# A change to a kernel

A Trainium2 kernel in Tile for eight cores. Each change is traced through the code before it is run; then its result is given, and at the end why.

## The inputs

From the reference program:

~~~python
D_MODEL = 1024
BATCH = 1
SEQ = 1024
DEPTH = 1
EPS = 1e-6
SSM_WIDTH = 512
SSM_GROUP = 16
SSM_GROUPS = SSM_WIDTH // SSM_GROUP
SSM_STATE = 64
DT_MIN = 1e-3
DT_MAX = 1e-1
NSA_HEADS = 8
NSA_KV_HEADS = 2
GQA_RATIO = NSA_HEADS // NSA_KV_HEADS
HEAD_DIM = 64
NSA_WIDTH = NSA_HEADS * HEAD_DIM
KV_WIDTH = NSA_KV_HEADS * HEAD_DIM
CMP_LEN = 32
CMP_STRIDE = 16
CMP_HIDDEN = 256
SLC_LEN = 64
N_SEL = 16
N_LOCAL = 2
WINDOW = 512
Q_BLOCK = 128
BIG = 1e4
REL_BUCKETS = 32
REL_MAX_DIST = 128
D_FF = -(-8 * D_MODEL // (3 * 256)) * 256
IN_SIZES = [SSM_WIDTH, NSA_WIDTH] + [KV_WIDTH] * 6 + [3 * NSA_HEADS, 2 * D_MODEL]
IN_COLS = sum(IN_SIZES)
IN_SPLITS = [int(v) for v in np.cumsum(IN_SIZES)[:-1]]
kernel_name = "hybrid_s5_nsa_gated_block"
~~~

The reference program's inputs, by name, type and shape, before any split over the cores:

~~~text
x: bfloat16 [1, 1024, 1024]
norm_mix_g: bfloat16 [1, 1024]
w_in: bfloat16 [1, 1024, 3864]
ssm_a_re: bfloat16 [1, 32, 64]
ssm_a_im: bfloat16 [1, 32, 64]
ssm_log_dt: bfloat16 [1, 32]
ssm_b_re: bfloat16 [1, 32, 64, 16]
ssm_b_im: bfloat16 [1, 32, 64, 16]
ssm_c_re: bfloat16 [1, 32, 16, 64]
ssm_c_im: bfloat16 [1, 32, 16, 64]
ssm_d: bfloat16 [1, 512]
ssm_w_glu: bfloat16 [1, 512, 512]
w_up_ssm: bfloat16 [1, 512, 1024]
cmp_pos_k: bfloat16 [1, 32, 64]
cmp_pos_v: bfloat16 [1, 32, 64]
cmp_w1_k: bfloat16 [1, 2048, 256]
cmp_w2_k: bfloat16 [1, 256, 64]
cmp_w1_v: bfloat16 [1, 2048, 256]
cmp_w2_v: bfloat16 [1, 256, 64]
rel_bias: bfloat16 [32, 8]
w_up_nsa: bfloat16 [1, 512, 1024]
w_out: bfloat16 [1, 1024, 1024]
norm_ffn_g: bfloat16 [1, 1024]
w_ffn_gate: bfloat16 [1, 1024, 2816]
w_ffn_up: bfloat16 [1, 1024, 2816]
w_ffn_down: bfloat16 [1, 2816, 1024]
norm_final_g: bfloat16 [1024]
~~~

## The kernel

This version passes the check below. Parts that the changes do not touch are left out, as marked.

~~~python
import math
import numpy as np
import ml_dtypes
import concourse.bass as bass
from concourse import mybir
BF = mybir.dt.bfloat16
F32 = mybir.dt.float32
AF = mybir.ActivationFunctionType
OP = mybir.AluOpType
AX = mybir.AxisListType
NEG = -1e30
TWO_PI = 2.0 * math.pi
# ... lines 13 to 48 left out
def kernel(tc, ins, outs):
    nc = tc.nc
    V, S, P, T, D = nc.vector, nc.scalar, nc.gpsimd, nc.tensor, nc.sync
# ... lines 52 to 77 left out
    d_f = nc.inline_tensor(f_cst, name="c_f32")
    with (
        tc.sbuf_pool(name="all", bufs=1) as kp,
        tc.tile_pool(name="dram", bufs=1, space=bass.MemoryType.DRAM) as dp,
        tc.psum_pool(name="psb", bufs=2) as pb,
        tc.psum_pool(name="pss", bufs=4) as pss,
    ):
        def big(nm):
            return pb.tile([128, 1024], F32, name=nm, tag="big")
        def sm(nm, dt=F32):
            return pss.tile([128, 512 if dt == F32 else 1024], dt, name=nm, tag="sm")
        plan = {"phase": 0.0, "tiles": []}
        def room(shape, dt, end, bufs=1):
# ... lines 91 to 101 left out
        def sb(shape, dt, nm, end=9, bufs=1):
            off, n = room(shape, dt, end, bufs)
            assert off is not None, (nm, n, plan["phase"])
            plan["tiles"].append((off, n, end))
            return kp.tile(shape, dt, name=nm, offset=off, tag="at_" + nm, bufs=bufs)
# ... lines 107 to 109 left out
        kk = sb([128, 8, 3, 128], BF, "kk")
        vv = sb([128, 8, 131], BF, "vv")
        qq = sb([128, 8, 128], BF, "qq")
        uq = sb([64, 8, 128], BF, "uq")
        hg = sb([128, 8, 64], BF, "hg")
# ... lines 115 to 117 left out
        with tc.collective(replica_groups=GROUPS, shared_outs=[t_[:] for t_ in (kk, vv, qq, uq, hg, z, oall, fin)], sems=8) as cc:
            sems = list(cc.sems)
            def exchange(dst, src, **pattern):
                sem = sems.pop(0)
                inc = cc.remote_dma_broadcast_einops(dst, src, remote_sem=sem, **pattern)
                cc.wait_inc(sem, inc, acquire=[dst])
            def a2a(dst, src, pattern):
                exchange(dst, src, rearrange=pattern)
            chain = []
            def bulk(out, in_, depth=2):
                d_ = D.dma_start(out=out, in_=in_)
                if len(chain) >= depth:
                    tc.add_manual_dep(d_.ins, chain[-depth].ins.name, mybir.DependencyInfo(mybir.DependencyClass.Sync, mybir.DependencyReason.DATA), reason="bulk chain")
                chain.append(d_)
            D.dma_start(out=x[:], in_=ins["x"][0])
            cstt = sb([128, 824], BF, "cstt")
            D.dma_start(out=cstt[:], in_=d_cst[:, :])
            ident = cstt[:, 0:128]
            jmat = cstt[:, 128:256]
            h4 = cstt[:, 256:384]
            mask = cstt[:, 384:512]
            adm = cstt[:, 512:640]
# ... lines 140 to 161 stand in the diff
            bim = ins["ssm_b_im"][0].rearrange("g p c -> p g c")
            P.dma_start(out=Bs[0:64], in_=bre)
# ... lines 164 to 187 stand in the diff
            S.activation(warm[:], mhalf[:], AF.Exp)
            def rstd_of(src, nm, junk):
                ss = sb([128, 1], F32, "ss_" + nm)
                S.activation(junk, src, AF.Square, accum_out=ss[:])
                ms = sb([128, 1], F32, "ms_" + nm)
                V.tensor_scalar(ms[:], ss[:], 1.0 / 1024, EPS, OP.mult, OP.add)
                r = sb([128, 1], F32, "r_" + nm)
                P.tensor_tensor(r[:], ms[:], mhalf[:], OP.pow)
                return r
            xn = sb([128, 1024], BF, "xn")
            r1 = rstd_of(x[:], "mix", xn[:])
            xv = x[:].rearrange("t (p k) -> t k p", k=8)
            gmb = gmix[:].unsqueeze(2).to_broadcast([128, 8, 128])
            psx = sm("ps_xT", BF)
            psv = psx[:].rearrange("p (k t) -> p k t", k=8)
# ... lines 203 to 209 stand in the diff
                V.tensor_tensor(prod[:, sl], psv[:, sl], gmb[:, sl], OP.mult)
                S.copy(hhi[:, sl], prod[:, sl])
                V.tensor_tensor(hlo[:, sl], prod[:, sl], hhi[:, sl], OP.subtract)
            r8 = sb([128, 1], F32, "r8")
            V.tensor_scalar(r8[:], r1[:], 0.125, None, OP.mult)
            wselt = sb([64, 4, 240], BF, "wselt", 2)
            D.dma_start(out=wselt[:], in_=d_w[0:64, :].rearrange("p (g c) -> p g c", g=4))
            w1bd = sb([128, 32, 128], BF, "w1bd", 3)
            P.memset(w1bd[0:64, :, 64:128], 0.0)
            P.memset(w1bd[64:128, :, 0:64], 0.0)
            for t, nm in enumerate(["cmp_w1_k", "cmp_w1_v"]):
                D.dma_start(out=w1bd[64 * t:64 * t + 64, :, 64 * t:64 * t + 64], in_=ins[nm][0].rearrange("(l d) h -> d l h", d=64))
            w2r = sb([128, 4, 64], BF, "w2r", 0)
            for t, nm in enumerate(["cmp_w2_k", "cmp_w2_v"]):
                D.dma_start(out=w2r[64 * t:64 * t + 64], in_=ins[nm][0].rearrange("(r h) d -> h r d", h=64))
            gsel = sb([128, 2], F32, "gsel", 0)
            d_gs = nc.inline_tensor(np.concatenate([np.tile(np.array([[1.0, 0.0]], np.float32), (4 * 128, 1)),
                                                    np.tile(np.array([[0.0, 1.0]], np.float32), (4 * 128, 1))]), name="c_gsel")
            pid = D.partition_id()
            D.dma_start(out=gsel[:], in_=d_gs[bass.ds(pid * 128, 128), :])
            wbr = []
            for t in range(4):
                t_ = sb([128, 8, 512], BF, "wbr%d" % t, 4)
                for h in range(2):
                    bulk(t_[:, 4 * h:4 * h + 4], wr[:, 4 * h:4 * h + 4, 1816 + 512 * t:1816 + 512 * t + 512])
                wbr.append(t_)
            wglu = sb([128, 4, 512], BF, "wglu", 5)
            bulk(wglu[:], ins["ssm_w_glu"][0].rearrange("(k p) n -> p k n", p=128))
            wus = sb([128, 4, 1024], BF, "wus", 5)
            wun = sb([128, 4, 1024], BF, "wun", 5)
            wout = sb([128, 8, 1024], BF, "wout", 5)
            for t_, nm, n in ((wus, "w_up_ssm", 4), (wun, "w_up_nsa", 4), (wout, "w_out", 8)):
                v_ = ins[nm][0].rearrange("(k p) n -> p k n", p=128)
# ... lines 243 to 245 left out
            wgr = ins["w_ffn_gate"][0].rearrange("(p k) n -> p k n", k=8)
            wur = ins["w_ffn_up"][0].rearrange("(p k) n -> p k n", k=8)
            wdr = ins["w_ffn_down"][0].rearrange("(m p) n -> p m n", p=128)
            def ffn_loads():
                for c in range(11):
                    if c not in wgu:
                        if room([128, 2, 8, 256], BF, 9)[0] is None:
                            return
                        wgu[c] = sb([128, 2, 8, 256], BF, "wgu%d" % c, 6.1)
                        bulk(wgu[c][:, 0], wgr[:, :, 256 * c:256 * c + 256])
                        bulk(wgu[c][:, 1], wur[:, :, 256 * c:256 * c + 256])
                for c in range(11):
                    if c not in wdt:
                        if room([128, 2, 1024], BF, 9)[0] is None:
# ... lines 260 to 265 stand in the diff
                for k in range(8):
                    if hl == 0:
                        T.matmul(pkv1[:, 0:512], h_[:, k], wkv[:, k, 0:512], start=(k == 0), stop=False, skip_group_check=True)
                        T.matmul(pkv2[:, 0:280], h_[:, k], wkv[:, k, 512:792], start=(k == 0), stop=False, skip_group_check=True)
                    else:
                        T.matmul(pkv1[:, 256:384], h_[:, k], wkv[:, k, 256:384], start=False, stop=(k == 7), skip_group_check=True)
                        T.matmul(pkv2[:, 0:128], h_[:, k], wkv[:, k, 512:640], start=False, stop=(k == 7), skip_group_check=True)
            kx = [sb([128, 2, 128], BF, "kx%d" % t, 0) for t in range(3)]
            for t, pp, o_ in ((0, pkv1, 256), (1, pkv2, 0)):
                src = pp[:, o_:o_ + 128].rearrange("p (g c) -> p g c", g=2)
                V.tensor_scalar(kx[t][:, :, 0:64], src, r1[:], None, OP.mult)
                V.scalar_tensor_tensor(kx[t][:, :, 64:128], src, r1[:], kx[t][:, :, 0:64], OP.mult, OP.subtract)
            S.activation(kx[2][:].rearrange("p g (t c) -> p t g c", t=2), pkv1[:, 0:256].rearrange("p (t g c) -> p t g c", t=2, g=2), AF.Copy, scale=r1[:])
            ksend = sb([128, 8, 3, 128], BF, "ksend", 0)
            for g in range(2):
# ... lines 281 to 284 left out
                e_ = V.tensor_copy if g == 0 else S.copy
# ... lines 286 to 288 left out
            for t, pp, o_ in ((0, pkv1, 384), (1, pkv2, 128)):
                src = pp[:, o_:o_ + 128].rearrange("p (g c) -> p g c", g=2).unsqueeze(2).to_broadcast([128, 2, 4, 64])
                dst = vsend[:, :, 64 * t:64 * t + 64].rearrange("p (g r) c -> p g r c", g=2)
# ... lines 292 to 311 left out
            S.copy(qsend[:, 4:8], psqv[:, 4:8])
            a2a(qq[:], qsend[:], "R p S f -> S p R f")
            pu = sm("ps_u")
            for k in range(8):
                T.matmul(pu[:], hhi[:, k], wu_[:, k], start=(k == 0), stop=(k == 7))
            ux = sb([128, 512], BF, "ux", 0)
            V.tensor_scalar(ux[:], pu[:], r1[:], None, OP.mult)
            psut = sm("ps_ut", BF)
            for h in range(8):
                T.transpose(psut[0:64, 128 * h:128 * h + 128], ux[:, 64 * h:64 * h + 64], ident)
            usend = sb([64, 8, 128], BF, "usend", 0)
            psutv = psut[0:64, :].rearrange("p (s t) -> p s t", s=8)
# ... lines 324 to 350 stand in the diff
                    return sb(shape, dt, nm, 2)
                psa = sm("ps_a", BF)
                T.transpose(psa[:, 0:4], A4[:, 0:128], ident[0:4, 0:4])
                T.transpose(psa[:, 4:8], A4[:, 128:256], ident[0:4, 0:4])
                T.transpose(psa[:, 64:128], CC[:, 0:128], ident[0:64, 0:64])
                T.transpose(psa[:, 128:192], CC[:, 128:256], ident[0:64, 0:64])
                T.transpose(psa[:, 192:224], post[:], ident[0:32, 0:32])
# ... lines 358 to 360 left out
                Cb = sf([128, 4, 16], "Cb")
                V.tensor_copy(Ca[:].rearrange("p g c -> p (g c)"), psa[:, 64:128])
                V.tensor_scalar(Ca[64:128].rearrange("p g c -> p (g c)"), psa[64:128, 64:128], -1.0, None, OP.mult)
                V.tensor_scalar(Cb[:].rearrange("p g c -> p (g c)"), psa[:, 128:192], -1.0, None, OP.mult)
# ... lines 365 to 371 stand in the diff
                    if add:
                        V.tensor_scalar(k_[:], src, add, MAGIC, OP.add, OP.add)
                        V.tensor_scalar(k_[:], k_[:], MAGIC, None, OP.subtract)
                        V.scalar_tensor_tensor(dst, src, add, k_[:], OP.add, OP.subtract)
                    else:
                        V.tensor_scalar(k_[:], src, MAGIC, None, OP.add)
                        V.tensor_scalar(k_[:], k_[:], MAGIC, None, OP.subtract)
                        V.tensor_tensor(dst, src, k_[:], OP.subtract)
                rnd.n = 0
                dt_ = sf([128, 4], "dt_")
                S.activation(dt_[:], ldt[:], AF.Exp)
# ... lines 383 to 386 left out
                V.tensor_scalar(ft[:], ft[:], 1.0 / TWO_PI, None, OP.mult)
                NA_ = 4 * 16
                tn = sf([128, 4, 16], "tn")
                V.tensor_tensor(tn[:], ft[:].unsqueeze(2).to_broadcast([128, 4, 16]), ncst.unsqueeze(1).to_broadcast([128, 4, 16]), OP.mult)
# ... lines 391 to 414 stand in the diff
                mg = sf([128, 4, 16], "mg")
                V.tensor_tensor(mg[:], xx[:].unsqueeze(2).to_broadcast([128, 4, 16]), ncst.unsqueeze(1).to_broadcast([128, 4, 16]), OP.mult)
                S.activation(mg[:], mg[:], AF.Exp)
                th = sf([128, 4], "th")
                S.activation(th[:], xx[:], AF.Tanh, scale=0.5)
                R_ = sf([128, 4, 16], "R_")
                I_ = sf([128, 4, 16], "I_")
                V.tensor_tensor(R_[:], mg[:], sn[:, 1].rearrange("p (g n) -> p g n", g=4), OP.mult)
                V.tensor_tensor(I_[:], mg[:], sn[:, 0].rearrange("p (g n) -> p g n", g=4), OP.mult)
                ex = mg[:, :, 8]
                em1 = sf([128, 4], "em1")
                V.scalar_tensor_tensor(em1[:], ex, 1.0, th[:], OP.add, OP.mult)
# ... lines 427 to 463 left out
                def cplx(eng, nm, i0, n, a_, b_2, op):
                    o = sf([128, 4, n, 16], nm, BF)
                    plan["phase"] += 0.01
                    u1 = sb([128, 4, n, 16], F32, nm + "_t1", plan["phase"])
                    u2 = sb([128, 4, n, 16], F32, nm + "_t2", plan["phase"])
                    sh = [128, 4, n, 16]
                    eng.tensor_tensor(u1[:], R_[:, :, i0:i0 + n].unsqueeze(3).to_broadcast(sh), a_[:].unsqueeze(2).to_broadcast(sh), OP.mult)
                    eng.tensor_tensor(u2[:], I_[:, :, i0:i0 + n].unsqueeze(3).to_broadcast(sh), b_2[:].unsqueeze(2).to_broadcast(sh), OP.mult)
                    eng.tensor_tensor(o[:], u1[:], u2[:], op)
                    return o
                PB = cplx(V, "PB", 7, 8, bs, bx, OP.add)
                PBx = cplx(V, "PBx", 7, 8, bx, bs, OP.subtract)
                CA = cplx(V, "CA", 0, 16, Ca, Cb, OP.add)
                CB = cplx(V, "CB", 8, 8, Cb, Ca, OP.subtract)
                psp = sm("ps_pt", BF)
                PT = sf([128, 8, 128], "PT", BF)
                for g in range(4):
# ... lines 481 to 499 stand in the diff
                uqf = uq[:].rearrange("p r t -> p (r t)")
                uqs = uqf.rearrange("p (j s) -> p s j", s=8)
                psU = sm("ps_U")
                for g in range(4):
# ... lines 504 to 507 left out
                S.copy(U[:].rearrange("p g j -> p (g j)"), psU[:])
                psX = big("ps_X")
# ... lines 510 to 528 left out
                for g in range(4):
                    o = psY[:, 128 * g:128 * g + 128]
                    T.matmul(o, U[:, g], MT[:, g], start=True, stop=False)
                    T.matmul(o, Gc[:, g, 0:128], CA[:, g, 8:16].rearrange("p n c -> p (n c)"), start=False, stop=False)
                    T.matmul(o, Gs[:, g, 0:128], CB[:, g].rearrange("p n c -> p (n c)"), start=False, stop=True)
                y32 = sf([128, 512], "y32")
                S.copy(y32[:], psY[:])
                y2 = sf([128, 512], "y2")
                V.tensor_tensor(y2[:], y32[:], y32[:], OP.mult)
                V.tensor_scalar(y2[:], y2[:], 0.044715, 1.0, OP.mult, OP.add)
                V.tensor_tensor(y2[:], y2[:], y32[:], OP.mult)
                S.activation(y2[:], y2[:], AF.Tanh, scale=math.sqrt(2.0 / math.pi))
                V.tensor_scalar(y32[:], y32[:], 0.5, None, OP.mult)
                zsend = sb([128, 8, 64], BF, "zsend", 4)
                for g in range(4):
                    V.scalar_tensor_tensor(zsend[:, :, 16 * g:16 * g + 16], y2[:, 128 * g:128 * g + 128].rearrange("p (t c) -> p t c", t=8), 1.0,
# ... lines 545 to 563 stand in the diff
            V.tensor_tensor(hy[:], hy[:], hx[:], OP.mult)
            S.activation(hy[:], hy[:], AF.Tanh, scale=math.sqrt(2.0 / math.pi))
            V.tensor_scalar(hx[:], hx[:], 0.5, None, OP.mult)
# ... lines 567 to 701 stand in the diff
                p_ = sm("pt_" + nm, BF)
                o = sb([128, 4, 128], BF, nm, 9)
                for k in range(4):
                    T.transpose(p_[:, 128 * k:128 * k + 128], src[:, 128 * k:128 * k + 128], ident)
# ... lines 706 to 708 left out
            pgl = sm("pgl")
            for m in range(4):
                for k in range(4):
                    T.matmul(pgl[:, 128 * m:128 * m + 128], wglu[:, k, 128 * m:128 * m + 128], zT[:, k], start=(k == 0), stop=(k == 3))
            gl = sb([128, 512], BF, "gl", 9)
            S.activation(gl[:], pgl[:], AF.Tanh, scale=0.5)
# ... lines 715 to 739 stand in the diff
                for k in range(8):
                    T.matmul(pw[:, 512 * n:512 * n + 512], tT[:, k], wout[:, k, 512 * n:512 * n + 512], start=(k == 0), stop=(k == 7))
                V.scalar_tensor_tensor(x1[:, 512 * n:512 * n + 512], pw[:, 512 * n:512 * n + 512], 0.5, x[:, 512 * n:512 * n + 512], OP.mult, OP.add)
            gffn = sb([128, 8], BF, "gffn")
            D.dma_start(out=gffn[:], in_=ins["norm_ffn_g"][0].rearrange("(p k) -> p k", k=8))
            gfin = sb([128, 1024], BF, "gfin", 9)
            D.dma_start(out=gfin[:], in_=bass.AP(ins["norm_final_g"], 0, [[0, 128], [1, 1024]]))
            r2 = rstd_of(x1[:], "ffn", xn[:])
# ... lines 748 to 751 left out
            ps2 = sm("ps_h2", BF)
# ... lines 753 to 791 left out
~~~

## The check

Each version is built for the chip and then run in the instruction-level simulator with its race detector on. The run must end, and the outputs must be finite and agree with the reference within bounds. A version can fail by a data race, a semaphore race, a deadlock, NaN or inf, wrong values, a read of memory that it has not written, or a refusal by the build. The simulator fills memory that was never written with NaN and refuses most reads of bytes that still belong to an earlier tile. Tile gives a tile its slot at its first write; tiles of one tag take their slots in the order in which the code first writes them, while other ready work may be reordered; a deadlock over slots is found when the kernel is built.

## Change 1, to the kernel above

~~~diff
--- before.py
+++ after.py
@@ -140,22 +140,23 @@
             selc = cstt[:, 640:824]
             gmix = sb([128, 8], BF, "gmix")
             D.dma_start(out=gmix[:], in_=ins["norm_mix_g"][0].rearrange("(p k) -> p k", k=8))
+            A4 = sb([4, 256], BF, "A4", 1)
+            for t, nm in enumerate(["ssm_a_re", "ssm_a_im"]):
+                S.dma_start(out=A4[:, 128 * t:128 * t + 128].rearrange("p (a n) -> p a n", a=2),
+                            in_=bass.AP(ins[nm], 0, [[64, 4], [0, 2], [1, 64]]))
+            CC = sb([64, 256], BF, "CC", 1)
+            P.dma_start(out=CC[:, 64:192].rearrange("p (a n) -> p a n", a=2), in_=bass.AP(ins["ssm_c_im"], 0, [[64, 64], [0, 2], [1, 64]]))
+            P.dma_start(out=CC[:].rearrange("p (a n) -> p a n", a=4)[:, 0:4:3], in_=bass.AP(ins["ssm_c_re"], 0, [[64, 64], [0, 2], [1, 64]]))
+            ldt = sb([128, 4], BF, "ldt", 1)
+            S.dma_start(out=ldt[:], in_=bass.AP(ins["ssm_log_dt"], 0, [[0, 128], [1, 4]]))
+            fct = sb([128, 147], F32, "fct", 1)
+            S.dma_start(out=fct[:], in_=d_f[:, :])
+            ncst = fct[:, 0:16]
+            jrow = fct[:, 16:144]
             wr = ins["w_in"][0].rearrange("(p k) n -> p k n", k=8)
             wkv = sb([128, 8, 792], BF, "wkv", 0)
-            D.dma_start(out=wkv[:, 0:4], in_=wr[:, 0:4, 1024:1816])
-            D.dma_start(out=wkv[:, 4:8], in_=wr[:, 4:8, 1024:1816])
-            fct = sb([128, 147], F32, "fct", 1)
-            D.dma_start(out=fct[:], in_=d_f[:, :])
-            ncst = fct[:, 0:16]
-            jrow = fct[:, 16:144]
-            A4 = sb([4, 256], BF, "A4", 1)
-            for t, nm in enumerate(["ssm_a_re", "ssm_a_im"]):
-                D.dma_start(out=A4[:, 128 * t:128 * t + 128].rearrange("p (a n) -> p a n", a=2),
-                            in_=bass.AP(ins[nm], 0, [[64, 4], [0, 2], [1, 64]]))
-            ldt = sb([128, 4], BF, "ldt", 1)
-            D.dma_start(out=ldt[:], in_=bass.AP(ins["ssm_log_dt"], 0, [[0, 128], [1, 4]]))
-            wq = sb([128, 8, 512], BF, "wq", 0)
-            D.dma_start(out=wq[:], in_=wr[:, :, 512:1024])
+            for k in range(0, 8, 2):
+                D.dma_start(out=wkv[:, k:k + 2], in_=wr[:, k:k + 2, 1024:1816])
             Bs = sb([128, 4, 16], BF, "Bs", 1)
             Bx = sb([128, 4, 16], BF, "Bx", 1)
             bre = ins["ssm_b_re"][0].rearrange("g p c -> p g c")
@@ -164,24 +165,23 @@
             P.dma_start(out=Bs[64:128], in_=bim)
             P.dma_start(out=Bx[0:64], in_=bim)
             P.dma_start(out=Bx[64:128], in_=bre)
-            CC = sb([64, 256], BF, "CC", 1)
-            cre = ins["ssm_c_re"][0].rearrange("g c p -> (g c) p")
-            cim = ins["ssm_c_im"][0].rearrange("g c p -> (g c) p")
-            D.dma_start(out=CC[:, 64:192].rearrange("p (a n) -> p a n", a=2), in_=bass.AP(ins["ssm_c_im"], 0, [[64, 64], [0, 2], [1, 64]]))
-            D.dma_start(out=CC[:].rearrange("p (a n) -> p a n", a=4)[:, 0:4:3], in_=bass.AP(ins["ssm_c_re"], 0, [[64, 64], [0, 2], [1, 64]]))
             tab = sb([33, 1], BF, "tab", 0)
             V.memset(tab[:], NEG)
-            D.dma_start(out=tab[0:32, :], in_=ins["rel_bias"][:, :])
+            S.dma_start(out=tab[0:32, :], in_=ins["rel_bias"][:, :])
             oht = sb([33, 752], BF, "oht", 0)
             D.dma_start(out=oht[:], in_=d_oh[:, :])
-            wu_ = sb([128, 8, 512], BF, "wu_", 0)
-            D.dma_start(out=wu_[:], in_=wr[:, :, 0:512])
+            wq = sb([128, 8, 512], BF, "wq", 0)
+            for k in range(0, 8, 4):
+                D.dma_start(out=wq[:, k:k + 4], in_=wr[:, k:k + 4, 512:1024])
             post = sb([32, 128], BF, "post", 1)
             D.dma_start(out=post[:, 0:64], in_=ins["cmp_pos_k"][0])
             D.dma_start(out=post[:, 64:128], in_=ins["cmp_pos_v"][0])
             dvec = sb([128, 4], BF, "dvec", 1)
             for b in range(8):
                 D.dma_start(out=dvec[16 * b:16 * b + 16, :], in_=ins["ssm_d"][0].rearrange("(g c) -> c g", g=4))
+            wu_ = sb([128, 8, 512], BF, "wu_", 0)
+            for k in range(0, 8, 4):
+                D.dma_start(out=wu_[:, k:k + 4], in_=wr[:, k:k + 4, 0:512])
             mhalf = sb([128, 1], F32, "mhalf")
             V.memset(mhalf[:], -0.5)
             warm = sb([128, 1], F32, "warm")
@@ -203,7 +203,7 @@
             for k in range(8):
                 T.transpose(psv[:, k], xv[:, k], ident)
             prod = sb([128, 8, 128], F32, "prod", 0)
-            hhi = sb([128, 8, 128], BF, "hhi", 0)
+            hhi = sb([128, 8, 128], BF, "hhi", 4)
             hlo = sb([128, 8, 128], BF, "hlo", 0)
             for hh in range(2):
                 sl = slice(4 * hh, 4 * hh + 4)
@@ -260,6 +260,21 @@
                             return
                         wdt[c] = sb([128, 2, 1024], BF, "wd%d" % c, 9)
                         bulk(wdt[c][:], wdr[:, 2 * c:2 * c + 2])
+            psr = big("ps_tab")
+            T.matmul(psr[0:1, 0:368], tab[:], oht[:, 0:368], start=True, stop=True)
+            T.matmul(psr[0:1, 512:896], tab[:], oht[:, 368:752], start=True, stop=True)
+            rows = sb([1, 752], BF, "rows", 0)
+            S.copy(rows[:, 0:368], psr[0:1, 0:368])
+            S.copy(rows[:, 368:752], psr[0:1, 512:896])
+            drow = dp.tile([1, 752], BF, name="drow")
+            P.dma_start(out=drow[:], in_=rows[:])
+            hk = sb([128, 256], BF, "hk", 4)
+            dra = drow[:]
+            P.dma_start(out=hk[:], in_=bass.AP(dra.tensor, dra.offset + 368, [[1, 128], [1, 256]]))
+            fz = sb([128, 128], BF, "fz", 4)
+            V.memset(fz[:], 0.0)
+            V.memset(fz[32:33, :], NEG)
+            P.dma_start(out=fz[0:16, :], in_=bass.AP(dra.tensor, dra.offset, [[16, 16], [1, 128]]))
             pkv1 = sm("ps_kv1")
             pkv2 = sm("ps_kv2")
             for hl, h_ in enumerate((hhi, hlo)):
@@ -324,27 +339,6 @@
             V.tensor_copy(usend[:, 0:4], psutv[:, 0:4])
             S.copy(usend[:, 4:8], psutv[:, 4:8])
             a2a(uq[:], usend[:], "R p S f -> S p R f")
-            psr = big("ps_tab")
-            T.matmul(psr[0:1, 0:368], tab[:], oht[:, 0:368], start=True, stop=True)
-            T.matmul(psr[0:1, 512:896], tab[:], oht[:, 368:752], start=True, stop=True)
-            rows = sb([1, 752], BF, "rows", 0)
-            S.copy(rows[:, 0:368], psr[0:1, 0:368])
-            S.copy(rows[:, 368:752], psr[0:1, 512:896])
-            drow = dp.tile([1, 752], BF, name="drow")
-            P.dma_start(out=drow[:], in_=rows[:])
-            hk = sb([128, 256], BF, "hk", 4)
-            dra = drow[:]
-            P.dma_start(out=hk[:], in_=bass.AP(dra.tensor, dra.offset + 368, [[1, 128], [1, 256]]))
-            fz = sb([128, 128], BF, "fz", 4)
-            V.memset(fz[:], 0.0)
-            V.memset(fz[32:33, :], NEG)
-            P.dma_start(out=fz[0:16, :], in_=bass.AP(dra.tensor, dra.offset, [[16, 16], [1, 128]]))
-            w2m = sb([128, 8, 192], BF, "w2m", 3)
-            V.memset(w2m[:], 0.0)
-            for g in range(2):
-                V.tensor_scalar(w2m[0:64, 4 * g:4 * g + 4, 0:64], w2r[0:64], gsel[0:64, g:g + 1], None, OP.mult)
-                V.tensor_scalar(w2m[0:64, 4 * g:4 * g + 4, 64:128], w2r[0:64], gsel[0:64, g:g + 1], None, OP.mult)
-                V.tensor_scalar(w2m[64:128, 4 * g:4 * g + 4, 128:192], w2r[64:128], gsel[64:128, g:g + 1], None, OP.mult)
             phase(1)
             if True:
                 def sf(shape, nm, dt=F32):
@@ -365,7 +359,7 @@
                 posT = sb([128, 32], BF, "posT", 3)
                 V.tensor_copy(posT[:], psa[:, 192:224])
                 are, aim = lam[:, 0:4], lam[:, 4:8]
-                def rnd(dst, src, add=0.0):
+                def rnd(dst, src, add=0.0, V=V):
                     k_ = sb(list(dst.shape), F32, "rk%d" % rnd.n, plan["phase"])
                     plan["phase"] += 0.01
                     rnd.n += 1
@@ -391,24 +385,28 @@
                 ang = sf([128, 2, 64], "ang")
                 tnf = tn[:].rearrange("p g n -> p (g n)")
                 rnd(ang[:, 0], tnf)
-                rnd(ang[:, 1], tnf, 0.25)
+                V.tensor_scalar(ang[:, 1], ang[:, 0], 0.0, None, OP.abs_max)
+                hpi = sf([128, 1], "hpi")
+                P.memset(hpi[:], 0.5 * math.pi)
                 f8 = sf([128, 4], "f8")
                 V.tensor_scalar(f8[:], ft[:], 8.0, None, OP.mult)
                 f8r = sf([128, 4], "f8r")
                 rnd(f8r[:], f8[:])
                 tj = sf([128, 4, 128], "tj")
-                V.tensor_tensor(tj[:], f8r[:].unsqueeze(2).to_broadcast([128, 4, 128]), jrow.unsqueeze(1).to_broadcast([128, 4, 128]), OP.mult)
+                P.tensor_tensor(tj[:], f8r[:].unsqueeze(2).to_broadcast([128, 4, 128]), jrow.unsqueeze(1).to_broadcast([128, 4, 128]), OP.mult)
                 angj = sf([128, 2, 512], "angj")
                 tjf = tj[:].rearrange("p g n -> p (g n)")
-                rnd(angj[:, 0], tjf)
-                rnd(angj[:, 1], tjf, 0.25)
+                rnd(angj[:, 0], tjf, V=P)
+                P.tensor_scalar(angj[:, 1], angj[:, 0], 0.0, None, OP.abs_max)
                 yr = sf([128, 8], "yr")
                 rnd(yr[:, 0:4], ft[:])
                 V.tensor_scalar(yr[:, 4:8], yr[:, 0:4], 0.5, None, OP.mult)
                 sn = sf([128, 2, 64], "sn")
-                S.activation(sn[:], ang[:], AF.Sin, scale=TWO_PI)
+                S.activation(sn[:, 0], ang[:, 0], AF.Sin, scale=TWO_PI)
+                S.activation(sn[:, 1], ang[:, 1], AF.Sin, scale=-TWO_PI, bias=hpi[:])
                 tjs = sf([128, 2, 512], "tjs")
-                S.activation(tjs[:], angj[:], AF.Sin, scale=TWO_PI)
+                S.activation(tjs[:, 0], angj[:, 0], AF.Sin, scale=TWO_PI)
+                S.activation(tjs[:, 1], angj[:, 1], AF.Sin, scale=-TWO_PI, bias=hpi[:])
                 s1 = sf([128, 8], "s1")
                 S.activation(s1[:], yr[:], AF.Sin, scale=TWO_PI)
                 sinT, cosT = tjs[:, 0], tjs[:, 1]
@@ -481,19 +479,20 @@
                     T.transpose(psp[:, 128 * g:128 * g + 128], PB[:, g].rearrange("p n c -> p (n c)"), ident)
                     T.transpose(psp[:, 512 + 128 * g:512 + 128 * g + 128], PBx[:, g].rearrange("p n c -> p (n c)"), ident)
                 V.tensor_copy(PT[:].rearrange("p a b -> p (a b)"), psp[:])
+                dv32 = sf([128, 4], "dv32")
+                V.tensor_copy(dv32[:], dvec[:])
+                dg = sf([128, 4, 128], "dg", BF)
+                for g in range(4):
+                    P.tensor_scalar(dg[:, g], ident, dv32[:, g:g + 1], None, OP.mult)
                 psm = sm("ps_m")
                 for g in range(4):
-                    T.matmul(psm[:, 128 * g:128 * g + 128], PB[:, g].rearrange("p n c -> p (n c)"),
-                             CA[:, g, 0:8].rearrange("p n c -> p (n c)"), start=True, stop=True)
-                MM = sf([128, 4, 128], "MM")
-                V.tensor_tensor(MM[:], psm[:].rearrange("p (g m) -> p g m", g=4), mask.unsqueeze(1).to_broadcast([128, 4, 128]), OP.mult)
+                    o = psm[:, 128 * g:128 * g + 128]
+                    T.matmul(o, dg[:, g], adm, start=True, stop=False)
+                    T.matmul(o, PB[:, g].rearrange("p n c -> p (n c)"), CA[:, g, 0:8].rearrange("p n c -> p (n c)"), start=False, stop=True)
                 MT = sf([128, 4, 128], "MT", BF)
-                dv32 = sf([128, 4], "dv32")
-                V.tensor_copy(dv32[:], dvec[:])
-                for g in range(4):
-                    V.scalar_tensor_tensor(MT[:, g], adm, dv32[:, g:g + 1], MM[:, g], OP.mult, OP.add)
+                V.tensor_tensor(MT[:], psm[:].rearrange("p (g m) -> p g m", g=4), mask.unsqueeze(1).to_broadcast([128, 4, 128]), OP.mult)
                 rho = sf([128, 4, 128], "rho")
-                V.tensor_copy(rho[:], mg[:, :, 15:16].to_broadcast([128, 4, 128]))
+                S.copy(rho[:], mg[:, :, 15:16].to_broadcast([128, 4, 128]))
                 V.memset(rho[:, :, 0:1], 0.0)
             if True:
                 phase(2)
@@ -545,19 +544,25 @@
                                            y32[:, 128 * g:128 * g + 128].rearrange("p (t c) -> p t c", t=8), OP.add, OP.mult)
             a2a(z[:], zsend[:], "R (S j) t f -> S (j t) R f")
             phase(3)
+            w2m = sb([128, 8, 192], BF, "w2m", 3)
+            P.memset(w2m[:], 0.0)
+            for g in range(2):
+                S.activation(w2m[0:64, 4 * g:4 * g + 4, 0:64], w2r[0:64], AF.Copy, scale=gsel[0:64, g:g + 1])
+                S.activation(w2m[0:64, 4 * g:4 * g + 4, 64:128], w2r[0:64], AF.Copy, scale=gsel[0:64, g:g + 1])
+                S.activation(w2m[64:128, 4 * g:4 * g + 4, 128:192], w2r[64:128], AF.Copy, scale=gsel[64:128, g:g + 1])
             psh = sm("ps_hb")
             for l in range(32):
                 T.matmul(psh[:, 0:1], w1bd[:, l], posT[:, l:l + 1], start=(l == 0), stop=(l == 31))
             hb = sb([128, 1], F32, "hb", 3)
             V.tensor_copy(hb[:], psh[:, 0:1])
-            kcv = sb([128, 1024], BF, "kcv", 3)
-            V.tensor_copy(kcv[:].rearrange("p (r f) -> p r f", r=8), kk[:, :, 2])
             psc = sm("ps_c")
             for l in range(32):
-                T.matmul(psc[:, 0:63], w1bd[:, l], kcv[:, l:l + 16 * 62 + 1:16], start=(l == 0), stop=(l == 31))
+                T.matmul(psc[:, 64 * (l // 16):64 * (l // 16) + 64], w1bd[:, l], kk[:, :, 2, l % 16:128:16], start=(l % 16 == 0), stop=(l % 16 == 15))
             hx = sb([128, 64], F32, "hx", 3)
             V.memset(hx[:], 0.0)
-            V.tensor_scalar(hx[:, 0:63], psc[:, 0:63], hb[:], None, OP.add)
+            hx1 = sb([128, 64], F32, "hx1", 3)
+            S.activation(hx1[:], psc[:, 0:64], AF.Identity, bias=hb[:])
+            V.tensor_tensor(hx[:, 0:63], psc[:, 65:128], hx1[:, 0:63], OP.add)
             hy = sb([128, 64], F32, "hy", 3)
             V.tensor_tensor(hy[:], hx[:], hx[:], OP.mult)
             V.tensor_scalar(hy[:], hy[:], 0.044715, 1.0, OP.mult, OP.add)
@@ -567,135 +572,126 @@
             hs = sb([128, 64], BF, "hs", 3)
             V.scalar_tensor_tensor(hs[:], hy[:], 1.0, hx[:], OP.add, OP.mult)
             exchange(hg[:], hs[:], repeat="R p f -> S p R f")
+            hgd = sb([128, 8, 2, 64], BF, "hgd", 3)
+            V.tensor_copy(hgd[:], hg[:].unsqueeze(2).to_broadcast([128, 8, 2, 64]))
             psk2 = sm("ps_kc")
             for r in range(8):
                 T.matmul(psk2[:, 0:64], w2m[:, r, 0:128], hg[:, r], start=(r == 0), stop=(r == 7))
             for r in range(8):
-                T.matmul(psk2[0:64, 64:128], hg[:, r], w2m[:, r, 128:192], start=(r == 0), stop=(r == 7))
-            kca = sb([128, 128], BF, "kca", 4)
-            kcb = sb([128, 128], BF, "kcb", 4)
-            V.memset(kca[:], 0.0)
-            V.memset(kcb[:], 0.0)
-            V.tensor_copy(kca[:, 0:63], psk2[:, 0:63])
-            V.tensor_tensor(kcb[0:64, 0:63], psk2[0:64, 0:63], kca[0:64, 0:63], OP.subtract)
-            vct = sb([128, 64], BF, "vct", 4)
+                T.matmul(psk2[:, 64:128], hgd[:, r].rearrange("p a n -> p (a n)"), w2m[:, r, 128:192], start=(r == 0), stop=(r == 7))
+            kct = sb([128, 64], BF, "kct", 4)
+            V.memset(kct[:], 0.0)
+            kch = sb([128, 64], BF, "kch", 4)
+            V.tensor_copy(kch[:, 0:63], psk2[:, 0:63])
+            V.tensor_copy(kct[0:64, 0:63], kch[0:64, 0:63])
+            V.tensor_tensor(kct[64:128, 0:63], psk2[64:128, 0:63], kch[64:128, 0:63], OP.subtract)
+            vct = sb([128, 2, 64], BF, "vct", 4)
             V.memset(vct[:], 0.0)
-            V.tensor_copy(vct[0:64, :], psk2[0:64, 64:128])
-            V.tensor_scalar(xn[:], x[:], r1[:], None, OP.mult)
-            xnv = xn[:].rearrange("t (p k) -> t k p", k=8)
-            psn = sm("ps_hT", BF)
-            psnv = psn[:].rearrange("p (k t) -> p k t", k=8)
-            for k in range(8):
-                T.transpose(psnv[:, k], xnv[:, k], ident)
-            hT = sb([128, 8, 128], BF, "hT", 4)
-            V.tensor_tensor(hT[:], psnv, gmb, OP.mult)
-            gT = sb([128, 16, 128], BF, "gT", 5)
+            V.tensor_copy(vct[0:64, 0], psk2[0:64, 64:128])
+            V.tensor_copy(vct[64:128, 1], psk2[64:128, 64:128])
+            r05 = sb([128, 1], F32, "r05")
+            V.tensor_scalar(r05[:], r1[:], 0.5, None, OP.mult)
+            gT = sb([128, 4, 512], BF, "gT", 5)
             def branch_gate(qd):
                 pg = sm("pg")
-                for e in range(4):
-                    for k in range(8):
-                        T.matmul(pg[:, 128 * e:128 * e + 128], wbr[qd][:, k, 128 * e:128 * e + 128], hT[:, k], start=(k == 0), stop=(k == 7))
-                S.activation(gT[:, 4 * qd:4 * qd + 4].rearrange("p m t -> p (m t)"), pg[:], AF.Tanh, scale=0.5)
-            ka, kb = [], []
-            for t in range(2):
-                a_ = sb([128, 1024], BF, "ka%d" % t, 4)
-                b_2 = sb([128, 1024], BF, "kb%d" % t, 4)
-                V.memset(b_2[64:128, :], 0.0)
-                V.tensor_copy(a_[0:64, :].rearrange("p (r f) -> p r f", r=8), kk[0:64, :, t])
-                V.tensor_copy(a_[64:128, :].rearrange("p (r f) -> p r f", r=8), kk[0:64, :, t])
-                V.tensor_copy(b_2[0:64, :].rearrange("p (r f) -> p r f", r=8), kk[64:128, :, t])
-                ka.append(a_)
-                kb.append(b_2)
+                for k in range(8):
+                    T.matmul(pg[:], hhi[:, k], wbr[qd][:, k], start=(k == 0), stop=(k == 7))
+                S.activation(gT[:, qd], pg[:], AF.Tanh, scale=r05[:])
+            qsw = sb([128, 8, 128], BF, "qsw", 4)
+            V.tensor_copy(qsw[0:64], qq[64:128])
+            V.tensor_copy(qsw[64:128], qq[0:64])
             gat = sb([128, 8, 3], F32, "gat", 4)
-            S.activation(gat[:], vv[:, :, 128:131], AF.Tanh, scale=0.5)
+            S.activation(gat[:, :, 2:3], vv[:, :, 128:129], AF.Tanh, scale=0.5)
+            S.activation(gat[:, :, 0:2], vv[:, :, 129:131], AF.Tanh, scale=0.5)
             V.tensor_scalar(gat[:], gat[:], 0.5, 0.5, OP.mult, OP.add)
             phase(4)
-            att = {}
             osend = sb([128, 8, 64], BF, "osend", 4)
-            if True:
-                st = {}
-                def atile(shape, dt, nm):
-                    n_, i_ = att.get(nm, (None, 0))
-                    if n_ is None:
-                        n_ = [sb(shape, dt, nm + str(b), 4) for b in range(3)]
-                    att[nm] = (n_, i_ + 1)
-                    return n_[i_ % 3]
-                for shape, dt, nm in (([128, 3], F32, "sums"), ([128, 3], F32, "maxes"), ([128, 1024], BF, "eP"), ([128, 1024], BF, "pT_"), ([128, 64], F32, "oo")):
-                    for _ in range(3):
-                        atile(shape, dt, nm)
-                ffn_loads()
-                def scores(ps, i, t, j0):
-                    for b0 in range(j0, i + 1, 4):
-                        b1 = min(b0 + 4, i + 1)
-                        o = ps[:, 128 * (b0 - j0):128 * (b1 - j0)]
-                        mms = [(o, qq[:, i], ka[t][:, 128 * b0:128 * b1]), (o, qq[:, i], kb[t][:, 128 * b0:128 * b1])]
-                        for j in range(b0, b1):
-                            oj = ps[:, 128 * (j - j0):128 * (j - j0) + 128]
-                            if j == i - 1 and j + 1 < b1:
-                                mms.append((ps[:, 128 * (j - j0):128 * (j - j0) + 256], jmat, hk[:, 0:256]))
-                            elif j == i - 1:
-                                mms.append((oj, jmat, hk[:, 0:128]))
-                            elif j == i and j == b0:
-                                mms.append((oj, jmat, hk[:, 128:256]))
-                            if t == 1 and i - j == 4:
-                                mms.append((oj, jmat, h4))
-                        for e, (o_, a, b) in enumerate(mms):
-                            T.matmul(o_, a, b, start=(e == 0), stop=(e == len(mms) - 1), skip_group_check=True)
-                def stage1(i, t):
-                    j0 = 0 if t == 0 else max(0, i - 4)
-                    n = i + 1 - j0
-                    if t == 0:
-                        st[i, "sum"] = atile([128, 3], F32, "sums")
-                        st[i, "m"] = atile([128, 3], F32, "maxes")
-                    sums, mx = st[i, "sum"], st[i, "m"]
-                    ps = big("pS")
-                    scores(ps, i, t, j0)
-                    V.tensor_reduce(mx[:, t:t + 1], ps[:, 0:128 * n], axis=AX.X, op=OP.max, negate=True)
-                    e_ = atile([128, 1024], BF, "eP")
-                    S.activation(e_[:, 0:128 * n], ps[:, 0:128 * n], AF.Exp, bias=mx[:, t:t + 1], accum_out=sums[:, t:t + 1])
-                    if t == 1:
-                        pc = sm("pC")
-                        T.matmul(pc[:, 0:128], qq[:, i], kca[:], start=True, stop=False)
-                        T.matmul(pc[:, 0:128], qq[:, i], kcb[:], start=False, stop=False)
-                        T.matmul(pc[:, 0:128], fz[:], selc[:, 56 - 8 * i:184 - 8 * i], start=False, stop=True)
-                        V.tensor_reduce(mx[:, 2:3], pc[:, 0:128], axis=AX.X, op=OP.max, negate=True)
-                        V.tensor_scalar(mx[:, 2:3], mx[:, 2:3], 1e20, None, OP.min)
-                        S.activation(e_[:, 128 * n:128 * n + 128], pc[:, 0:128], AF.Exp, bias=mx[:, 2:3], accum_out=sums[:, 2:3])
-                    st[i, t] = (e_, j0, n)
-                def stage2(i, t):
-                    e_, j0, n = st.pop((i, t))
-                    nn = n + t
-                    pt = sm("pT", BF)
-                    for e in range(nn):
-                        T.transpose(pt[:, 128 * e:128 * e + 128], e_[:, 128 * e:128 * e + 128], ident)
-                    pT_ = atile([128, 1024], BF, "pT_")
-                    if t == 0:
-                        S.copy(pT_[:, 0:128 * nn], pt[:, 0:128 * nn])
-                        st[i, "o"] = sm("pO")
-                    else:
-                        V.tensor_copy(pT_[:, 0:128 * nn], pt[:, 0:128 * nn])
-                    pO = st[i, "o"]
-                    for e in range(n):
-                        T.matmul(pO[:, 64 * t:64 * t + 64], pT_[:, 128 * e:128 * e + 128], vv[:, j0 + e, 64 * t:64 * t + 64], start=(e == 0), stop=(e == n - 1))
-                    if t == 1:
-                        T.matmul(pO[:, 128:192], pT_[:, 128 * n:128 * n + 128], vct[:], start=True, stop=True)
-                        sums = st[i, "sum"]
-                        V.tensor_scalar(sums[:], sums[:], 1e-30, None, OP.max)
-                        V.reciprocal(sums[:], sums[:])
-                        V.tensor_tensor(sums[:, 0:2], sums[:, 0:2], gat[:, i, 1:3], OP.mult)
-                        V.tensor_tensor(sums[:, 2:3], sums[:, 2:3], gat[:, i, 0:1], OP.mult)
-                        oo = atile([128, 64], F32, "oo")
-                        V.tensor_scalar(oo[:], pO[:, 0:64], sums[:, 0:1], None, OP.mult)
-                        V.scalar_tensor_tensor(oo[:], pO[:, 64:128], sums[:, 1:2], oo[:], OP.mult, OP.add)
-                        V.scalar_tensor_tensor(osend[:, i], pO[:, 128:192], sums[:, 2:3], oo[:], OP.mult, OP.add)
-                units = [(i, t) for i in range(8) for t in range(2)]
-                for u_, un in enumerate(units):
-                    stage1(*un)
-                    if u_ > 0:
-                        stage2(*units[u_ - 1])
-                    if u_ in (3, 6, 9, 12):
-                        branch_gate(u_ // 3 - 1)
-                stage2(*units[-1])
+            sums = sb([128, 8, 3], F32, "sums", 4)
+            mx = sb([128, 8, 3], F32, "mx", 4)
+            obuf = sb([128, 8, 192], F32, "obuf", 4)
+            eP = [sb([128, 1024], BF, "eP%d" % b, 4) for b in range(3)]
+            pTs = [sb([128, 1024], BF, "pTs%d" % b, 4) for b in range(3)]
+            eC = sb([128, 8, 64], BF, "eC", 4)
+            pCT = sb([128, 4, 128], BF, "pCT", 4)
+            ffn_loads()
+            pc = sm("pC")
+            for i in range(8):
+                o = pc[:, 64 * i:64 * i + 64]
+                T.matmul(o, qq[:, i], kct[:], start=True, stop=False)
+                T.matmul(o, qsw[:, i], kct[:], start=False, stop=False)
+                T.matmul(o, fz[:], selc[:, 56 - 8 * i:120 - 8 * i], start=False, stop=True)
+            V.tensor_reduce(mx[:, :, 2], pc[:].rearrange("p (i n) -> p i n", i=8), axis=AX.X, op=OP.max, negate=True)
+            V.tensor_scalar(mx[:, :, 2], mx[:, :, 2], 1e20, None, OP.min)
+            for i in range(8):
+                S.activation(eC[:, i], pc[:, 64 * i:64 * i + 64], AF.Exp, bias=mx[:, i, 2:3], accum_out=sums[:, i, 2:3])
+            ptc = sm("pTc", BF)
+            for i in range(4):
+                T.transpose(ptc[:, 128 * i:128 * i + 128], eC[:, 2 * i:2 * i + 2].rearrange("p a n -> p (a n)"), ident)
+            V.tensor_copy(pCT[:].rearrange("p a n -> p (a n)"), ptc[:, 0:512])
+            st = {}
+            def scores(ps, i, t, j0):
+                for b0 in range(j0, i + 1, 4):
+                    b1 = min(b0 + 4, i + 1)
+                    o = ps[:, 128 * (b0 - j0):128 * (b1 - j0)]
+                    mms = [(o, qq[:, i], kk[:, b0:b1, t]), (o, qsw[:, i], kk[:, b0:b1, t])]
+                    for j in range(b0, b1):
+                        oj = ps[:, 128 * (j - j0):128 * (j - j0) + 128]
+                        if j == i - 1 and j + 1 < b1:
+                            mms.append((ps[:, 128 * (j - j0):128 * (j - j0) + 256], jmat, hk[:, 0:256]))
+                        elif j == i - 1:
+                            mms.append((oj, jmat, hk[:, 0:128]))
+                        elif j == i and j == b0:
+                            mms.append((oj, jmat, hk[:, 128:256]))
+                        if t == 1 and i - j == 4:
+                            mms.append((oj, jmat, h4))
+                    for e, (o_, a, b) in enumerate(mms):
+                        T.matmul(o_, a, b, start=(e == 0), stop=(e == len(mms) - 1), skip_group_check=True)
+            def stage1(u, i, t):
+                j0 = 0 if t == 0 else max(0, i - 4)
+                n = i + 1 - j0
+                ps = big("pS")
+                scores(ps, i, t, j0)
+                V.tensor_reduce(mx[:, i, t:t + 1], ps[:, 0:128 * n], axis=AX.X, op=OP.max, negate=True)
+                e_ = eP[u % 3]
+                S.activation(e_[:, 0:128 * n], ps[:, 0:128 * n], AF.Exp, bias=mx[:, i, t:t + 1], accum_out=sums[:, i, t:t + 1])
+                st[i, t] = (e_, j0, n)
+            def stage2(u, i, t):
+                e_, j0, n = st.pop((i, t))
+                pt = sm("pT", BF)
+                for e in range(n):
+                    T.transpose(pt[:, 128 * e:128 * e + 128], e_[:, 128 * e:128 * e + 128], ident)
+                pT_ = pTs[u % 3]
+                if t == 0:
+                    S.copy(pT_[:, 0:128 * n], pt[:, 0:128 * n])
+                    st[i, "o"] = sm("pO")
+                else:
+                    V.tensor_copy(pT_[:, 0:128 * n], pt[:, 0:128 * n])
+                pO = st[i, "o"]
+                for e in range(n):
+                    T.matmul(pO[:, 64 * t:64 * t + 64], pT_[:, 128 * e:128 * e + 128], vv[:, j0 + e, 64 * t:64 * t + 64], start=(e == 0), stop=(e == n - 1))
+                if t == 1:
+                    T.matmul(pO[:, 128:192], pCT[:, i // 2], vct[:, i % 2], start=True, stop=True)
+                    S.copy(obuf[:, i], pO[:, 0:192])
+            def combine(i0):
+                sl = sums[:, i0:i0 + 4]
+                V.tensor_scalar(sl, sl, 1e-30, None, OP.max)
+                V.reciprocal(sl, sl)
+                V.tensor_tensor(sl, sl, gat[:, i0:i0 + 4], OP.mult)
+                ob = obuf[:, i0:i0 + 4].rearrange("p i (t c) -> p i t c", t=3)
+                V.tensor_tensor(ob, ob, sl.unsqueeze(3).to_broadcast([128, 4, 3, 64]), OP.mult)
+                V.tensor_tensor(ob[:, :, 0], ob[:, :, 0], ob[:, :, 1], OP.add)
+                V.tensor_tensor(osend[:, i0:i0 + 4], ob[:, :, 0], ob[:, :, 2], OP.add)
+            units = [(i, t) for i in range(7, -1, -1) for t in range(2)]
+            for u_, un in enumerate(units):
+                stage1(u_, *un)
+                if u_ > 0:
+                    stage2(u_ - 1, *units[u_ - 1])
+                if u_ == 8:
+                    combine(4)
+                if u_ in (1, 4, 7, 10):
+                    branch_gate(u_ // 3)
+            stage2(len(units) - 1, *units[-1])
+            combine(0)
             a2a(oall[:], osend[:], "R p S f -> S p R f")
             phase(5)
             def tok_t(src, nm):
@@ -715,25 +711,25 @@
             z2 = sb([128, 4, 128], BF, "z2", 9)
             V.scalar_tensor_tensor(z2[:].rearrange("p k t -> p (k t)"), gl[:], 1.0, zT[:].rearrange("p k t -> p (k t)"), OP.add, OP.mult)
             oT = tok_t(oall[:].rearrange("p r f -> p (r f)"), "oT")
+            ta = sb([128, 2, 512], F32, "ta", 9)
+            tb_ = sb([128, 2, 512], F32, "tb_", 9)
+            tt = sb([128, 2, 512], BF, "tt", 9)
+            for n in range(2):
+                pa = sm("pa")
+                for k in range(4):
+                    T.matmul(pa[:], z2[:, k], wus[:, k, 512 * n:512 * n + 512], start=(k == 0), stop=(k == 3))
+                V.scalar_tensor_tensor(ta[:, n], gT[:, n], 1.0, pa[:], OP.add, OP.mult)
             tT = sb([128, 8, 128], BF, "tT", 9)
-            ta = sb([128, 8, 128], F32, "ta", 9)
-            tb_ = sb([128, 8, 128], F32, "tb_", 9)
-            for h in range(2):
-                pa = sm("pa")
-                for e in range(4):
-                    m = 4 * h + e
-                    for k in range(4):
-                        T.matmul(pa[:, 128 * e:128 * e + 128], wus[:, k, 128 * m:128 * m + 128], z2[:, k], start=(k == 0), stop=(k == 3))
-                V.scalar_tensor_tensor(ta[:, 4 * h:4 * h + 4].rearrange("p k t -> p (k t)"), gT[:, 4 * h:4 * h + 4].rearrange("p k t -> p (k t)"), 1.0, pa[:], OP.add, OP.mult)
-            for h in range(2):
+            for n in range(2):
                 pn = sm("pn")
-                for e in range(4):
-                    m = 4 * h + e
-                    for k in range(4):
-                        T.matmul(pn[:, 128 * e:128 * e + 128], wun[:, k, 128 * m:128 * m + 128], oT[:, k], start=(k == 0), stop=(k == 3))
-                tbv = tb_[:, 4 * h:4 * h + 4].rearrange("p k t -> p (k t)")
-                V.scalar_tensor_tensor(tbv, gT[:, 8 + 4 * h:12 + 4 * h].rearrange("p k t -> p (k t)"), 1.0, pn[:], OP.add, OP.mult)
-                V.scalar_tensor_tensor(tT[:, 4 * h:4 * h + 4].rearrange("p k t -> p (k t)"), ta[:, 4 * h:4 * h + 4].rearrange("p k t -> p (k t)"), 0.5, tbv, OP.mult, OP.add)
+                for k in range(4):
+                    T.matmul(pn[:], oT[:, k], wun[:, k, 512 * n:512 * n + 512], start=(k == 0), stop=(k == 3))
+                V.scalar_tensor_tensor(tb_[:, n], gT[:, 2 + n], 1.0, pn[:], OP.add, OP.mult)
+                V.scalar_tensor_tensor(tt[:, n], ta[:, n], 0.5, tb_[:, n], OP.mult, OP.add)
+                ptt = sm("ptt", BF)
+                for k in range(4):
+                    T.transpose(ptt[:, 128 * k:128 * k + 128], tt[:, n, 128 * k:128 * k + 128], ident)
+                S.copy(tT[:, 4 * n:4 * n + 4].rearrange("p k t -> p (k t)"), ptt[:, 0:512])
             pw = big("pw")
             x1 = sb([128, 1024], F32, "x1", 9)
             for n in range(2):
~~~

### Trace

1. Hunks, in order.
 - Loads: `A4`, `CC`, `ldt`, `fct`, `tab` change queue; `wkv`, `wq`, `wu_` are split.
 - `hhi` end 0 becomes 4.
 - The `psr`/`rows`/`drow`/`hk`/`fz` block moves ahead of `pkv1`; `w2m` leaves that place.
 - `rnd` gains `V=V`; cosines use `abs_max` and `hpi`; part of this moves to `P`.
 - `MM` goes; `dg` and an accumulating `psm` replace it; `rho` is copied on `S`.
 - `w2m` is built after `phase(3)` on `P` and `S`; `kcv` goes; `psc` holds two halves of 64 columns.
 - `hgd`, `kct`, `kch`, two-slot `vct`, `qsw` replace `kca`, `kcb`, `ka`, `kb`; `hT` goes.
 - Attention runs from 7 down to 0, with batched compressed scores and `combine`.
 - Gates and up projections become token-major, with a transpose into `tT`.

2. Loads. `wkv` is written for k = 0, 2, 4, 6, two planes each, so all eight; `wq` and `wu_` for k = 0 and 4. `CC` gets columns 64:192 from c_im and blocks 0 and 3 from c_re, as before. `A4`, `CC`, `ldt` and `fct` have end 1 and are consumed in phase 1. No bytes are left out.

3. Table block. `tab` and `oht` are written before the moved matmuls. `psr` takes a "big" slot and is read by two `S.copy`; the next "big" tiles come later. `hk` and `fz` have end 4 and are read in phase 4. Nothing here is read early.

4. Sine and cosine. `angj[:, 0]` is a fraction in [-0.5, 0.5]. The new cosine is sin(pi/2 - 2 pi |a|), whose argument lies in [-pi/2, pi/2], and equals cos(2 pi a). `hpi` is set by `P.memset` before `S` reads it. The Pool work touches SBUF only (`tj`, `rk`, `angj`), so the Trainium skill's ban on GpSimd in PSUM is respected.

5. `psm`. For each g, `dg` is ident times d, so `dg.T @ adm` is d[row] * adm, opened with start=True; the PB product adds with start=False. Only one group is open at a time in that bank. The mask now multiplies the diagonal term also; that needs `adm` to lie inside `mask`. Both constants' values are left out.

6. Compressed hidden layer. For l = 0, `kk[:, :, 2, 0:128:16]` gives 8 x 8 = 64 columns, token 16j; l = 15 closes half 0; l = 16 opens half 1 with the same strides; l = 31 closes it. Old value j was the sum over l of W[l] k[16j+l], that is A[j] + B[j+1]. The new code adds `psc[:, 65:128]` (B[1..63]) to `hx1[:, 0:63]` (A[0..62]). The second start clears bits, not data, per the Trainium skill's PSUM page, and half 0 is finished. The sums agree.

7. `psk2`. `hgd` repeats `hg` twice, so lhsT has 128 columns and V rows appear on partitions 0:64 and 64:128. `kct` holds the high part below and the residue above; `qq` plus `qsw` cover all four products. `vct[:, 0]` is zero above, `vct[:, 1]` zero below, and `pCT[:, i // 2]` carries two blocks, so i % 2 selects correctly.

8. Gates. Old weights were `sums[0:2]` with gat 1:3 and `sums[2]` with gat 0. New `gat[..., 2]` is vv column 128 and `gat[..., 0:2]` columns 129:131. The order matches `obuf` thirds.

9. Schedule. u = 0 is (7,0), u = 8 is stage1 of (3,0), then stage2 of (4,1), then `combine(4)` over i = 4..7, all complete. The last stage2 is (0,1), then `combine(0)`. `eP` and `pTs` rotate by u % 3, with dependencies tracked on the tiles. `branch_gate` runs at 1, 4, 7, 10 with 0..3.

10. Token-major tail. `pg` is hhi.T @ wbr scaled by `r05` = r1/2, matching tanh(0.5 r1 x). `hhi` with end 4 is still planned in phase 4. `gT` 0, 1 feed `ta` and 2, 3 feed `tb_`; each n transposes four blocks into `tT[:, 4n:4n+4]`. All eight are written.

11. Lifetimes of the moved `w2m` inputs. `w2r = sb([128, 4, 64], BF, "w2r", 0)` and `gsel = sb([128, 2], F32, "gsel", 0)` keep end 0. Formerly they were read before `phase(1)`. Now `S.activation(w2m[0:64, ...], w2r[0:64], AF.Copy, scale=gsel[...])` stands after `phase(3)`. Does the planner still hold their bytes? `plan["tiles"]` records (offset, size, end); tiles used through phase 4 carry end 4, so end 0 means free once phase 1 begins. The diff raised `hhi` to 4 for just such a late read, but not these two.

12. What follows if a phase 1 or 2 tile takes those 520 bytes? Candidates are many small `sf` tiles: `dt_`, `th`, `em1`, `f8`, `hpi`, `dv32`, 4 to 16 bytes each. Such a tile's first write must wait for the release of `w2r` or `gsel`, and release depends on every accessor, the phase 3 activation included. That activation writes `w2m`, 3072 bytes planned after `phase(3)`, plausibly on space of phase 1 and 2 tiles; its memset then waits for their release, which depends on the phase 1 tile. That is a cycle over slots, found at the build.

13. Does a line prevent the overlap? The hole lies between `w1bd` (end 3) and `wbr` (end 4), with larger end-0 holes elsewhere (`wkv` 12672 bytes, `wq` and `wu_` 8192 each). Which hole `room` picks is decided on its left-out lines. A tightest-gap choice lands there; a lowest-address choice might not.

14. Forecast. Arithmetic and indices close. The one unclosed access is the phase 3 read of `w2r` and `gsel`, planned to end at phase 0. If their bytes are reused, the first failure is a wait cycle between the reusing tile and the late reader, ahead of any wrong data. The overlap depends on unseen placement, so a pass stays possible; deadlock is the leading failure.

Verdict before the run: it deadlocks (chance of passing: 42 in 100).

### Result

The version was refused by the build.

~~~text
AssertionError: tensor_scalar on nc.gpsimd: op0=abs_max and op1=bypass must each be one of bypass, add, subtract, mult, max, min, is_equal, is_gt, is_ge, is_le, is_lt, the Pool engine's TENSOR_SCALAR op set (neuron-cc: NCC_IXCG966 "Instruction engine check failed (Pool)"; a bit-vector op pair is a Vector-engine-only form there, NCC_IBIR766). not_equal and the bit-vector ops run on nc.vector.tensor_scalar; divide, pow, mod and abs_max on neither engine's tensor_scalar
~~~

## Trying a fix

The build refuses `P.tensor_scalar(angj[:, 1], angj[:, 0], 0.0, None, OP.abs_max)`. The message lists the ops that the Pool engine's TENSOR_SCALAR takes; `abs_max` is absent, while `op1=bypass` is listed. Change 1 brought the line in when it replaced the second `rnd` on `tjf`. Step 4 checked the memory that Pool touches, not the op. The message's last clause rules `abs_max` out of either engine's tensor_scalar, so the like line on `ang` needs mending too, although the message refuses only the instruction on `nc.gpsimd`. A repair that keeps the new cosine must supply |a| from permitted ops. On Pool, 2*max(a, 0) - a equals |a| exactly, with listed `max` and `mult` and the `subtract` that `rnd` already issues there. On Vector, max(-a, a) is one `scalar_tensor_tensor`. Both cosines and the move to Pool stay.

~~~diff
--- before.py
+++ after.py
@@ -386,5 +386,5 @@
                 tnf = tn[:].rearrange("p g n -> p (g n)")
                 rnd(ang[:, 0], tnf)
-                V.tensor_scalar(ang[:, 1], ang[:, 0], 0.0, None, OP.abs_max)
+                V.scalar_tensor_tensor(ang[:, 1], ang[:, 0], -1.0, ang[:, 0], OP.mult, OP.max)
                 hpi = sf([128, 1], "hpi")
                 P.memset(hpi[:], 0.5 * math.pi)
@@ -398,5 +398,6 @@
                 tjf = tj[:].rearrange("p g n -> p (g n)")
                 rnd(angj[:, 0], tjf, V=P)
-                P.tensor_scalar(angj[:, 1], angj[:, 0], 0.0, None, OP.abs_max)
+                P.tensor_scalar(angj[:, 1], angj[:, 0], 0.0, 2.0, OP.max, OP.mult)
+                P.tensor_tensor(angj[:, 1], angj[:, 1], angj[:, 0], OP.subtract)
                 yr = sf([128, 8], "yr")
                 rnd(yr[:, 0:4], ft[:])
~~~

No printed `abs_max` remains, and both replacements give the same magnitude without rounding, so the cosine arguments stay within half of pi. No tile is added, so no space total moves. What the refusal may have hidden is the late read of `w2r` and `gsel`, whose end is 0; if the left-out planner reuses their bytes, a deadlock can follow. The relation of `adm` to `mask` is also unseen. These weigh more than the patch itself. Chance of passing: 62 in 100.

The patched version deadlocked.

~~~text
concourse.bass_interp.DeadlockException: Deadlock detected!
Tile r05_739 (needed by I-740, InstTensorScalarPtr from kernel.py::594) is waiting for a slot of tag 'at_r05' of pool 'all' (bufs=1); live tiles on the bytes of that tag's free slots: I__438.
Tile CA_t2_492 (needed by I-494, InstTensorTensor from kernel.py::470) is waiting for a slot of tag 'at_CA_t2' of pool 'all' (bufs=1); live tiles on the bytes of that tag's free slots: dvec_154.
Tile kct_729 (needed by I-730, InstMemset from kernel.py::584) is waiting for a slot of tag 'at_kct' of pool 'all' (bufs=1); live tiles on the bytes of that tag's free slots: R__437.
Tile vct_735 (needed by I-736, InstMemset from kernel.py::590) is waiting for a slot of tag 'at_vct' of pool 'all' (bufs=1); live tiles on the bytes of that tag's free slots: I__438, R__437.
[cut]
~~~

### A second try, on top of the first

The refusal is gone and hid a deadlock. `CA_t2` waits for bytes that `dvec` holds; `r05`, `kct` and `vct` wait for `R_` and `I_`, which the blocked `CA` product reads. The message is cut. `dvec` has end 1, but `rnd` and `cplx` push `plan["phase"]` past 1, so the planner likely counts its bytes free when `CA_t2` is placed. The copy into `dv32` comes later in the code; likely `dv32` waits in turn for bytes behind `CA_t2`. Change 1 reordered the tiles around `dvec`, likely moving it there. One repair is to hold such a tile through its last reader. `fct` is read in `tj` and `mg` after `rnd`; `Bs` and `Bx` likely are read late too; these and `dvec` get end 2. Step 11 found the same slip in `w2r` and `gsel`, which get end 3.

~~~diff
--- before.py
+++ after.py
@@ -150,5 +150,5 @@
             ldt = sb([128, 4], BF, "ldt", 1)
             S.dma_start(out=ldt[:], in_=bass.AP(ins["ssm_log_dt"], 0, [[0, 128], [1, 4]]))
-            fct = sb([128, 147], F32, "fct", 1)
+            fct = sb([128, 147], F32, "fct", 2)
             S.dma_start(out=fct[:], in_=d_f[:, :])
             ncst = fct[:, 0:16]
@@ -158,6 +158,6 @@
             for k in range(0, 8, 2):
                 D.dma_start(out=wkv[:, k:k + 2], in_=wr[:, k:k + 2, 1024:1816])
-            Bs = sb([128, 4, 16], BF, "Bs", 1)
-            Bx = sb([128, 4, 16], BF, "Bx", 1)
+            Bs = sb([128, 4, 16], BF, "Bs", 2)
+            Bx = sb([128, 4, 16], BF, "Bx", 2)
             bre = ins["ssm_b_re"][0].rearrange("g p c -> p g c")
             bim = ins["ssm_b_im"][0].rearrange("g p c -> p g c")
@@ -177,5 +177,5 @@
             D.dma_start(out=post[:, 0:64], in_=ins["cmp_pos_k"][0])
             D.dma_start(out=post[:, 64:128], in_=ins["cmp_pos_v"][0])
-            dvec = sb([128, 4], BF, "dvec", 1)
+            dvec = sb([128, 4], BF, "dvec", 2)
             for b in range(8):
                 D.dma_start(out=dvec[16 * b:16 * b + 16, :], in_=ins["ssm_d"][0].rearrange("(g c) -> c g", g=4))
@@ -220,8 +220,8 @@
             for t, nm in enumerate(["cmp_w1_k", "cmp_w1_v"]):
                 D.dma_start(out=w1bd[64 * t:64 * t + 64, :, 64 * t:64 * t + 64], in_=ins[nm][0].rearrange("(l d) h -> d l h", d=64))
-            w2r = sb([128, 4, 64], BF, "w2r", 0)
+            w2r = sb([128, 4, 64], BF, "w2r", 3)
             for t, nm in enumerate(["cmp_w2_k", "cmp_w2_v"]):
                 D.dma_start(out=w2r[64 * t:64 * t + 64], in_=ins[nm][0].rearrange("(r h) d -> h r d", h=64))
-            gsel = sb([128, 2], F32, "gsel", 0)
+            gsel = sb([128, 2], F32, "gsel", 3)
             d_gs = nc.inline_tensor(np.concatenate([np.tile(np.array([[1.0, 0.0]], np.float32), (4 * 128, 1)),
                                                     np.tile(np.array([[0.0, 1.0]], np.float32), (4 * 128, 1))]), name="c_gsel")
~~~

With these ends no printed reader follows a reuse of its tile's bytes, so each wait points back to earlier code. The held tiles add about 1.4 KB per partition in phases 1 and 2, while the later `w2m` frees 3072 bytes there, so room should suffice. Risks are a left-out late reader that the new placement exposes, a fragmented gap, and numerical faults such as `adm` outside `mask`, which the deadlock would have hidden. Chance of passing: 72 in 100.

The patched version passed the check.

The run confirms that the deadlock is gone with all four hunks together. They raise the ends of six tiles, and no hunk was tested alone. The message ties `dvec` to the wait of `CA_t2`; that `fct`, `Bs`, `Bx`, `w2r` and `gsel` also had to be held is not proven. The patched version was not run on a chip. The two patches together cure both faults, and the second gives up only the earlier reuse of those bytes. The message shows that `dvec` lay on bytes that `CA_t2` needed; that change 1 moved it there, and what `dv32` waited for, were guesses that rest on left-out lines. Holding the tile longer is not the only repair: copying `dvec` into `dv32` before the first `rnd` is another for that tile, and was not tried.

## Why change 1 failed

The rule that decides the refusal comes from the message: Pool's `tensor_scalar` takes a fixed set of ops. The builder asserts on the instruction alone, so shapes, timing and data play no part. Before the change both cosines came from `rnd` with 0.25, which uses only adding and subtracting.

The second fault has another rule. Of tiles placed by offset that overlap, Tile keeps the first writes in program order, and each waits for the last use of the tiles written earlier on its bytes. A tile whose end has passed while the code still has a reader for it can therefore block its successor while that reader waits behind the successor. The old kernel had the same end and the same late copy, and passed; its placement likely kept such a cycle from closing, but the planner's lines are left out.

On a chip. The build refuses this version, so no program exists and nothing reaches a chip.

The trace in hindsight. Step 4 missed the refusal. What it says of memory holds, but it cleared the "Pool work" by saying it "touches SBUF only (`tj`, `rk`, `angj`)", which tests the memory but never the operation. The printed diff showed a new op, `OP.abs_max`, on `P` and on `V`.

Step 2 held the end-1 tiles safe because they "are consumed in phase 1". That leaves out that `rnd` and `cplx` add 0.01 to the phase, and it does not list `dvec`. It was the place to ask which end-1 tiles are read after the first `rnd`.

Steps 11 to 14 forecast a wait cycle, and one did appear once the refusal was mended. The kind of fault was right, but step 14 was wrong to put it first, since the refusal came before it, and the printed part of the report names `dvec`, not `w2r` or `gsel`. Whether those two took part is not shown, since their ends were raised in the same patch. Step 12's 520 bytes do recount: 512 for `w2r` and 8 for `gsel`. Step 14's "Arithmetic and indices close" left operation legality out.

To carry over. When a change introduces an ALU op or moves a `tensor_scalar` from the Vector engine to Pool, check that op against the set the builder accepts for that instruction on that engine, as well as the memory its operands lie in. When it also reorders planned tiles, check each tile's end against its last reader, counting every small step of the phase.
